# A change to a kernel

A Trainium2 kernel in raw Bass. Each change is traced through the code before it is run; then its result is given, and at the end why.

## The inputs

From the reference program:

~~~python
D_MODEL = 2048
BATCH = 1
SEQ = 256
DEPTH = 1
DEC_BATCH = 8
DEC_SEQ = 4
PAST_LEN = 256
PAGE_SIZE = 128
MIX_W = D_MODEL
HG_W = MIX_W // 2
SB_W = MIX_W - HG_W
HG_DK = 128
HG_HEADS = HG_W // HG_DK
HG_DV = HG_W // HG_HEADS
SB_DH = 128
SB_HEADS = SB_W // SB_DH
IN_W = 4 * HG_W + 3 * SB_W
HG_CHUNK = 64
SB_QBLOCK = 128
SB_SCALE = 1.0 / math.sqrt(SB_DH)
SB_BIAS_INIT = -6.0
N_GROUPS = 4
EXPERTS_PER_GROUP = 8
N_EXPERTS = N_GROUPS * EXPERTS_PER_GROUP
TOP_K = 2
EXPERT_FF = D_MODEL // 4
ALPHA = (2.0 * DEPTH) ** 0.25
BETA = (8.0 * DEPTH) ** -0.25
LN_EPS = 1e-5
RMS_EPS = 1e-6
kernel_name = 'hymba_hgrn2_stickbreak_hmoe_step'
~~~

The reference program's inputs, by name, type and shape:

~~~text
x_prompt: float32 [1, 256, 2048]
x_sample: float32 [8, 4, 2048]
cache_k: float32 [1, 20, 128, 8, 128]
cache_v: float32 [1, 20, 128, 8, 128]
state_hgrn: float32 [1, 8, 8, 128, 128]
page_table: int32 [8, 2]
c_prompt: float32 [1, 2048]
c_sample: float32 [8, 2048]
hg_lb_logits: float32 [2, 1024]
w_ada: float32 [1, 2048, 12288]
b_ada: float32 [1, 12288]
w_in: float32 [1, 2048, 7168]
hg_norm: float32 [1, 128]
sb_norm: float32 [1, 128]
sb_bias: float32 [1, 8]
w_o: float32 [1, 2048, 2048]
ln1_g: float32 [1, 2048]
ln1_b: float32 [1, 2048]
w_gr: float32 [1, 2048, 4]
b_gr: float32 [1, 4]
w_er: float32 [1, 2048, 4, 8]
b_er: float32 [1, 4, 8]
w_gate: float32 [1, 32, 2048, 512]
w_up: float32 [1, 32, 2048, 512]
w_down: float32 [1, 32, 512, 2048]
ln2_g: float32 [1, 2048]
ln2_b: float32 [1, 2048]
~~~

## The kernel

This version passes the check below. Parts that the changes do not touch are left out, as marked.

~~~python
from contextlib import ExitStack
import concourse.bass as bass
from concourse import mybir
F32 = mybir.dt.float32
I32 = mybir.dt.int32
U32 = mybir.dt.uint32
ACT = mybir.ActivationFunctionType
ALU = mybir.AluOpType
AX = mybir.AxisListType.X
P = 128
D = 2048
KC = D // P
TP, NSEQ, SS = 256, 8, 4
TS = NSEQ * SS
T = TP + TS
H = 8
R = 1 + NSEQ
PAST, PAGE = 256, 128
NPG = PAST // PAGE
# ... lines 20 to 23 left out
NG, NEG, NE, FF = 4, 8, 32, 512
NL = NG + NE
B = 64
NBLK = NE + (2 * T) // B - 1
CH = 32
SLOTS = 8
MOE_CHUNKS = 12
TILES = [(0, 128), (128, 128), (256, 32)]
# ... lines 32 to 38 stand in the diff
        def sem(name):
            return ctx.enter_context(nc.semaphore(name))
        ps = ctx.enter_context(nc.psum_tensor("ps", [P, 8, 512], F32))
        ring = sb("ring", [P, SLOTS, D])
        ident = sb("ident", [P, P])
        tri = sb("tri", [P, P])
        ones = sb("ones", [P, P])
# ... lines 46 to 48 left out
        strict4 = sb("strict4", [TS, TS])
# ... lines 50 to 64 left out
        epsr = sb("epsr", [P, 2])
# ... lines 66 to 69 left out
        arena = sb("arena", [P, ARENA])
        def area(at, *shape, parts=P):
            n = 1
            for s in shape:
                n *= s
            assert at + n <= ARENA, (at, shape)
            v = arena[0:parts, at:at + n]
            if len(shape) == 1:
                return v
            names = "abcde"[:len(shape)]
            return v.rearrange(f"p ({' '.join(names)}) -> p {' '.join(names)}",
                               **{k: s for k, s in zip(names, shape)})
# ... lines 82 to 122 left out
        qpad = area(TOK + 2048, 4, NSEQ, TS)
# ... lines 124 to 127 left out
        r2 = [area(13824 + T * i, T) for i in range(4)]
        mu = area(14976, T)
        rstd = area(15264, T)
        lt1 = area(15552, T)
# ... lines 132 to 138 stand in the diff
        xg = area(8192, D, parts=B)
        xgT = area(10240, KC, B)
        hid = area(11264, 256)
        hsil = area(11520, 256)
        hT = area(11776, 2, P)
# ... lines 144 to 162 stand in the diff
        u_ready, evac_act, evac_dve = sem("u_ready"), sem("evac_act"), sem("evac_dve")
        kout_pe, kout_evac = sem("kout_pe"), sem("kout_evac")
        (z_pe, z_dve, soft_act, sp_ready, c_pe, d_dve, a_ready, o_pe, o_evac) = (sem(n) for n in (
            "z_pe", "z_dve", "soft_act", "sp_ready", "c_pe", "d_dve", "a_ready", "o_pe", "o_evac"))
        kT_pe, kT_act, kT_dve, zr_pe, zr_dve, zt_pe, zt_dve = (
            sem(n) for n in ("kT_pe", "kT_act", "kT_dve", "zr_pe", "zr_dve", "zt_pe", "zt_dve"))
        ss_pe, ss_dve, ss_act = sem("ss_pe"), sem("ss_dve"), sem("ss_act")
        hg_pe, hg_dve, hg_act, vblk_ready, lb_dve, lb_act = (
            sem(n) for n in ("hg_pe", "hg_dve", "hg_act", "vblk_ready", "lb_dve", "lb_act"))
        kd_pe, kd_act, u_pe, u_dve = sem("kd_pe"), sem("kd_act"), sem("u_pe"), sem("u_dve")
        us_pe, us_dve, os_pe = sem("us_pe"), sem("us_dve"), sem("os_pe")
        qpad_ready, osr_dve, osr_pe, osm_dve = (sem(n) for n in ("qpad_ready", "osr_dve", "osr_pe", "osm_dve"))
        hgo_pe, hgo_act = sem("hgo_pe"), sem("hgo_act")
        nsq_act, nm_pe, nrs_act, nm_dve = sem("nsq_act"), sem("nm_pe"), sem("nrs_act"), sem("nm_dve")
        xa_ready, wo_dve, wo_act, st_pe = sem("xa_ready"), sem("wo_dve"), sem("wo_act"), sem("st_pe")
        ln_dve, rstd_act, x1_act, u2_dve = sem("ln_dve"), sem("rstd_act"), sem("x1_act"), sem("u2_dve")
        rt_pe, rt_dve, rt_act, tt_pe, tt_act = (sem(n) for n in ("rt_pe", "rt_dve", "rt_act", "tt_pe", "tt_act"))
        plan_ready, idx_ready = sem("plan_ready"), sem("idx_ready")
# ... lines 181 to 189 stand in the diff
        vm = rta(108, 3)
        gmax = rta(111, 3)
        gone = rta(114, 3, NG)
# ... lines 193 to 214 left out
        onesNE = rta(962, NE)
        rsel = [rta(994 + 192 * k, 3, B) for k in range(2)]
        NB1 = NBLK + 1
        bsel = [rta(1378 + 123 * k, 3, NB1) for k in range(2)]
        eid = rta(1624, NB1, parts=1)
        ecmp = area(13824, NB1, NE, parts=1)
        gate2 = sb("gate2", [P, 2, 3])
# ... lines 222 to 232 stand in the diff
        block = ctx.enter_context(nc.Block())
        def bc(ap, at, n):
            v = ap.unsqueeze(at)
            return v.to_broadcast([*v.shape[:at], n, *v.shape[at + 1:]])
        N_MIX, N_SQ, N_SV, N_V, N_WO = 2 * KC, 2 * KC + 96, 2 * KC + 112, 2 * KC + 128, 2 * KC + 136
        MIX = 3 * SLOTS
        def used(n):
            return SLOTS + n + 1
# ... lines 241 to 245 left out
        def _(sp):
            def put(n_wait, slot, src):
                sp.wait_ge(ring_used, n_wait)
                sp.dma_start(ring[:, slot, :], src).then_inc(slot_loaded[slot], 16)
            sp.dma_start(cin[:], cT.rearrange("p m r -> p (m r)")).then_inc(c_loaded, 16)
            sp.dma_start(pages[:], page_table[:]).then_inc(pages_loaded, 16)
# ... lines 252 to 265 left out
            sp.wait_ge(pages_loaded, 16)
            def put_pages(n, b, cache):
                sp.wait_ge(ring_used, n + 1)
                for pg in range(NPG):
                    i = b * NPG + pg
                    page = sp.value_load(pages[0:1, i:i + 1], min_val=0, max_val=NPHYS - 1)
                    sp.dma_start(ring[:, n % SLOTS, pg * 1024:(pg + 1) * 1024],
                                 cache[bass.ds(page, 1)].rearrange("g p n -> p (g n)")
# ... lines 274 to 276 left out
                put_pages(N_SV + 2 * c + 1, c, cache_k)
            for b in range(NSEQ):
                put_pages(N_V + b, b, cache_v)
# ... lines 280 to 303 stand in the diff
            sp.wait_ge(ssample_stored, H * 16)
            sp.wait_ge(u2_stored, 3 * 16)
            sp.wait_ge(out_stored, 3 * 16)
        @block.gpsimd
        def _(pool):
            count = [0]
            def link(ins):
                count[0] += 1
                ins.then_inc(pool_step, 1)
                pool.wait_ge(pool_step, count[0])
# ... lines 314 to 320 left out
            pool.dma_start(biasb[:], sb_bias.partition_broadcast(P)).then_inc(small_loaded, 16)
            pool.dma_start(ln1t[:], ln1[:]).then_inc(small_loaded, 16)
            pool.dma_start(wr[:], w_r[:]).then_inc(small_loaded, 16)
            pool.dma_start(br[:], b_r.partition_broadcast(P)).then_inc(small_loaded, 16)
            for j in range(4):
                pool.dma_start(bg2[32 * j:32 * j + 32, :], b_g2[j].partition_broadcast(32)).then_inc(small_loaded, 16)
# ... lines 327 to 363 left out
            pool.sem_inc(consts_ready, 1)
# ... lines 365 to 368 left out
            for h in range(H):
                if h >= 1:
                    pool.wait_ge(us_pe, 2 * h)
                nc.gpsimd.tensor_tensor(vblk, bc(tok[0:TS, 5, h * P:(h + 1) * P], 1, NSEQ),
                                        bc(seqmask[:], 2, P), ALU.mult).then_inc(vblk_ready, 1)
                pool.wait_ge(us_dve, 3 * (h + 1))
                pool.dma_start(s_s[:, h].rearrange("b p v -> p b v"), s0[h % 2]).then_inc(ssample_stored, 16)
                if h + 2 < H:
                    pool.wait_ge(ssample_stored, 16 * (h + 1))
                    pool.dma_start(s0[h % 2], state[:, h + 2].rearrange("b p v -> p b v")
                                   ).then_inc(s0_loaded[h % 2], 16)
                if h % 4 == 3:
                    pool.wait_ge(u_dve, 8 * (h // 4 + 1))
                    pool.dma_start(s_p[h - 3:h + 1].rearrange("h p v -> p h v"), shist[:, 7, :, :]
                                   ).then_inc(sprompt_stored, 16)
            for i, (t0, tn) in enumerate(TILES):
                pool.wait_ge(kout_evac, i + 1)
                dst = k_p[t0:t0 + tn, :] if i < 2 else k_s[:]
                pool.dma_start(dst, kstage[0:tn, i, :]).then_inc(k_stored, 16)
            pool.wait_ge(evac_act, 24)
            pool.wait_ge(evac_dve, 24)
            for i, (t0, tn) in enumerate(TILES):
                dst = v_p[t0:t0 + tn, :] if i < 2 else v_s[:]
                pool.dma_start(dst, tok[0:tn, i, :]).then_inc(v_stored, 16)
# ... lines 393 to 404 stand in the diff
            pool.wait_ge(plan_ready, 2)
            nblocks = pool.value_load(plan[0:1, NB1:NB1 + 1], min_val=0, max_val=NBLK)
            pool.wait_ge(u2_stored, 3 * 16)
            def gather(n):
                pool.wait_ge(idx_ready, n)
                pool.sem_inc(wait_carrier, 1)
                nc.gpsimd.indirect_dma_start(out=xg, out_offset=None, in_=u2_rows[:],
                                             in_offset=bass.IndirectOffsetOnAxis(idx1[:, 0:1], 0)
                                             ).then_inc(gathered, 16)
# ... lines 414 to 435 stand in the diff
            def ada_chunk(slot, is_loaded, t, freed):
                pe.wait_ge(slot_loaded[slot], is_loaded)
                if t == 0 and freed is not None:
                    pe.wait_ge(rows_copied, freed)
                for j in range(4):
                    last = mm(ps[32 * j:32 * j + 32, 0, :], silu_c[:, t, :], ring[:, slot, 512 * j:512 * (j + 1)],
                              start=(t == 0), stop=(t == KC - 1))
                last.then_inc(ring_used, 1)
# ... lines 444 to 450 left out
            def head_chunk(slot, bank):
# ... lines 452 to 454 left out
                last.then_inc(ring_used, 1)
            def row_chunk(slot, c):
# ... lines 457 to 461 left out
                last.then_inc(ring_used, 1)
            pe.sem_inc(ring_used, SLOTS)
            pe.sem_inc(hT_pe, 1)
# ... lines 465 to 508 left out
            for half in range(2):
# ... lines 510 to 525 left out
                for c in range(8):
# ... lines 527 to 536 left out
                    for h in range(4):
                        k = heads[h]
                        last = mm(ps[:, 2, P * h:P * (h + 1)], kdt[r0:r0 + CH, tt, h, :],
                                  tok[r0:r0 + CH, 3 + tt, P * k:P * (k + 1)], start=True, stop=True,
                                  tile_position=(r0, 0))
# ... lines 542 to 560 left out
                for pair in range(2):
                    if pair == 1:
                        pe.wait_ge(osr_dve, half + 1)
                        nc.tensor.transpose(ps[:, 3, P:2 * P], osr, ident[:]).then_inc(osr_pe, 1)
# ... lines 565 to 629 left out
            for h in range(H + 2):
# ... lines 631 to 675 left out
                if h == 5:
                    pe.wait_ge(ss_act, 2)
                    for b in range(NSEQ):
# ... lines 679 to 685 left out
                        last.then_inc(ring_used, 1)
# ... lines 687 to 696 left out
            for k in range(2 * H):
# ... lines 698 to 700 left out
                mm(ps[:, 2 + k % 2, 0:T], ones[:], sqo[k % 2], start=True, stop=True).then_inc(nm_pe, 1)
# ... lines 702 to 705 left out
            def sums(m):
                pe.wait_ge(wo_act, m + 1)
                mm(ps[:, 2, 0:T], ones[:], rT[:, m, :], start=(m == 0), stop=(m == KC - 1))
                mm(ps[:, 3, 0:T], ones[:], r2[m % 4], start=(m == 0), stop=(m == KC - 1)).then_inc(st_pe, 1)
            for m in range(KC):
# ... lines 711 to 717 left out
                last.then_inc(ring_used, 1)
# ... lines 719 to 722 left out
            pe.sem_inc(moe_used, SLOTS)
# ... lines 724 to 728 left out
            def turn_tokens(n, src):
                i, q = n // 4 % 3, n % 4
                t0, tn = TILES[i]
                if n >= 2:
                    pe.wait_ge(tt_act, n - 1)
# ... lines 734 to 743 left out
            pe.wait_ge(rt_dve, 1)
# ... lines 745 to 753 left out
            pe.wait_ge(rt_dve, 2)
# ... lines 755 to 759 left out
            pe.wait_ge(tt_act, 24)
            pe.sem_inc(moe_used, MOE_CHUNKS - SLOTS)
            pe.wait_ge(ss_dve, 5)
            pe.wait_ge(plan_ready, 2)
            nblocks = pe.value_load(plan[0:1, NB1:NB1 + 1], min_val=0, max_val=NBLK)
            def turn_rows(n):
                pe.wait_ge(gathered, n * 16)
                pe.sem_inc(wait_carrier, 1)
                for m in range(KC):
                    last = nc.tensor.transpose(ps[:, m // 8, B * (m % 8):B * (m % 8 + 1)], xg[:, P * m:P * (m + 1)],
                                               ident[0:B, 0:B])
                last.then_inc(x_turned, 1)
            turn_rows(1)
            for j in range(4):
                if j >= 1:
                    pe.wait_ge(g2_act, j)
                r = slice(32 * j, 32 * j + 32)
                mm(ps[:, 2, :], rowsel[r, 0:P], ada_rows[r, :], start=True, stop=True, tile_position=(32 * j, 0))
# ... lines 778 to 783 stand in the diff
                    for c in range(8):
                        pe.wait_ge(moe_loaded[c], i * 16 + 16)
                        for t in range(4):
                            for s in range(2):
                                last = mm(ps[B * s:B * (s + 1), 2 + c // 4, 0:256], xgT[:, 4 * (c % 4) + t, :],
                                          ring[:, c, 512 * t + 256 * s:512 * t + 256 * (s + 1)],
                                          start=(c % 4 == 0 and t == 0), stop=(c % 4 == 3 and t == 3))
# ... lines 791 to 801 stand in the diff
                            for s in range(2):
                                last = mm(ps[B * s:B * (s + 1), 5 + nn, :], hT[:, q % 2, B * (q // 2):B * (q // 2 + 1)],
# ... lines 804 to 809 stand in the diff
            count = [0]
            def link(ins):
                count[0] += 1
# ... lines 813 to 819 stand in the diff
                for c in range(0, SLOTS, 2):
                    act.wait_ge(ring_used, g * MIX + used(N_MIX + 3 * c + 2))
                    nc.scalar.copy(hf_hq[:, bass.ds(g * H + c, 1), :].rearrange("p a t -> p (a t)"),
                                   ps[:, 4 + c % 4, 0:T]).then_inc(evac_act, 1)
            def evacuate_head(dst, n, bank):
                act.wait_ge(ring_used, used(n))
                nc.scalar.copy(dst, ps[:, bank, 0:T]).then_inc(evac_act, 1)
            def evacuate_rows(n, slot):
                act.wait_ge(ring_used, used(n))
                for i, (t0, tn) in enumerate(TILES):
# ... lines 830 to 832 left out
            A(lbt[:, 2, :], lbt[:, 2, :], ACT.Exp).then_inc(lb_act, 1)
# ... lines 834 to 836 left out
            A(t1, hf, ACT.Exp, scale=-1.0).then_inc(hg_act, 1)
# ... lines 838 to 840 left out
            A(t1, t1, ACT.Ln).then_inc(hg_act, 1)
# ... lines 842 to 844 left out
            A(khat, t1, ACT.Exp, scale=-1.0).then_inc(hg_act, 1)
# ... lines 846 to 850 left out
            A(dec[:, :, 8:16], bs[:, :, :, SS - 1], ACT.Exp).then_inc(hg_act, 1)
            evacuate_head(hg[:, 4, :], N_G + 3 * 4, 4)
            act.wait_ge(hg_dve, 4)
            A(t1, t1, ACT.Exp).then_inc(hg_act, 1)
# ... lines 855 to 858 left out
            A(t1, hg, ACT.Exp, scale=-1.0).then_inc(hg_act, 1)
            evacuate_rows(N_MIX + 3 * MIX + 3 * 3 + 2, 3)
            for half in range(2):
# ... lines 862 to 868 left out
                nc.scalar.copy(kdts, ps[0:TS, 7, :].rearrange("p (h s) -> p h s", s=P)).then_inc(kd_act, 1)
# ... lines 870 to 876 left out
            act.wait_ge(sprompt_stored, 2 * 16)
            for c in range(SLOTS):
                if c == 3:
                    act.wait_ge(ssample_stored, H * 16)
# ... lines 881 to 888 left out
            for h in range(H + 1):
                if h < H:
# ... lines 891 to 896 left out
                    A(e, e, ACT.Ln, bias=1.0).then_inc(soft_act, 1)
                if h >= 1:
# ... lines 899 to 902 left out
                    A(aa[k % 2], zn[k % 2], ACT.Exp).then_inc(a_ready, 1)
                if h == 1:
# ... lines 905 to 910 left out
                    A(eN, eN, ACT.Ln, bias=1.0).then_inc(ss_act, 1)
                if h == 4:
# ... lines 913 to 916 left out
                    A(aN, dN, ACT.Exp).then_inc(ss_act, 1)
# ... lines 918 to 922 left out
            for k in range(2 * H + 1):
                if k < 2 * H:
                    if k >= 2:
                        act.wait_ge(nm_pe, k - 1)
                    A(sqo[k % 2], (hout if k < H else mixT)[:, k, :], ACT.Square).then_inc(nsq_act, 1)
                if k >= 1:
# ... lines 929 to 933 left out
                    A(rst[j % 2], rst[j % 2], ACT.Exp, scale=-0.5).then_inc(nrs_act, 1)
            for m in range(KC):
# ... lines 936 to 938 left out
                A(r2[m % 4], rT[:, m, :], ACT.Square).then_inc(wo_act, 1)
            act.wait_ge(ln_dve, 1)
            link(A(lt1, lt1, ACT.Ln, bias=epsr[:, 1:2]))
            A(rstd, lt1, ACT.Exp, scale=-0.5).then_inc(rstd_act, 1)
            for m in range(KC):
                act.wait_ge(ln_dve, 2 + m // 4)
                A(rT[:, m, :], rT[:, m, :], ACT.Identity, bias=ln1t[:, 1, m:m + 1], scale=ln1t[:, 0, m:m + 1]
# ... lines 946 to 948 left out
            nc.scalar.copy(lgT[:], ps[0:NL, 4, 0:T]).then_inc(rt_act, 1)
            for n in range(12):
                t0, tn = TILES[n // 4]
# ... lines 952 to 964 stand in the diff
                  ps[0:tn, 6 + n % 2, :].rearrange("t (m p) -> t m p", m=4), ACT.Copy, scale=ALPHA
                  ).then_inc(tt_act, 1)
            act.wait_ge(plan_ready, 2)
            nblocks = act.value_load(plan[0:1, NB1:NB1 + 1], min_val=0, max_val=NBLK)
# ... lines 969 to 975 stand in the diff
                nc.scalar.copy(g2p[:, 512 * j:512 * (j + 1)], ps[:, 2, :])
                nc.scalar.copy(g2s[0:TS, 512 * j:512 * (j + 1)], ps[0:TS, 3, :]).then_inc(g2_act, 1)
            with act.Fori(0, NBLK) as i:
                with act.If(i < nblocks):
                    act.wait_ge(moe_used, i * MOE_CHUNKS + (MOE_CHUNKS + 4))
                    act.wait_ge(hid_dve, i + 1)
# ... lines 982 to 1002 stand in the diff
            count = [0]
            def link(ins):
                count[0] += 1
                ins.then_inc(dve_step, 1)
# ... lines 1007 to 1013 stand in the diff
            link(v.reciprocal(ctmp[:], ctmp[:]))
            v.tensor_tensor(silu_c[:, :, 0:R], cin[:].rearrange("p (m r) -> p m r", r=R),
                            ctmp[:].rearrange("p (m r) -> p m r", r=R), ALU.mult).then_inc(silu_c_ready, 1)
# ... lines 1017 to 1019 left out
            v.tensor_tensor(lbt[:, 2, :], lbt[:, 1, :], lbt[:, 0, :], ALU.subtract).then_inc(lb_dve, 1)
            def copy_rows_out(n_used, turned, bias=None):
                dve.wait_ge(ring_used, n_used)
# ... lines 1023 to 1026 left out
                else:
                    v.tensor_tensor(ada_rows[:], ps[:, 0, :], bias, ALU.add).then_inc(rows_copied, 1)
            def add_bias(six):
                dve.wait_ge(rows_turned, six + 1)
                for c in range(4):
                    src = ps[:, 1, P * c:P * (c + 1)].rearrange("p (j r) -> p j r", j=4)[:, :, 0:R]
                    dst = adaT[:, bass.ds(six, 1)].rearrange("p a (j c) r -> p c (a j) r", j=4)[:, c]
                    bias = badaT[:, bass.ds(six, 1), :].rearrange("p a (j c) -> p c (a j)", j=4)[:, c]
# ... lines 1035 to 1051 left out
            with dve.Fori(0, 2) as g:
                for c in range(1, SLOTS, 2):
                    if c == 7:
                        copy_rows_out(g * MIX + used(N_MIX + 22), g + 2)
                    dve.wait_ge(ring_used, g * MIX + used(N_MIX + 3 * c + 2))
# ... lines 1057 to 1059 left out
            def evacuate_head(dst, n, bank):
                dve.wait_ge(ring_used, used(n))
                v.tensor_copy(dst, ps[:, bank, 0:T]).then_inc(evac_dve, 1)
            def evacuate_rows(n, slot):
                dve.wait_ge(ring_used, used(n))
# ... lines 1065 to 1191 left out
            for c in range(SLOTS + 1):
# ... lines 1193 to 1204 left out
                if c >= 1:
                    dve.wait_ge(zt_pe, c)
                    src = ps[:, 7, :].rearrange("p (g h t) -> p g h t", g=NPG, h=H)
                    v.tensor_copy(zP4[:, :, c - 1], src[:, :, :, SS * (c - 1):SS * c]).then_inc(zt_dve, 1)
            dve.wait_ge(hgo_pe, 4)
            for h in range(H + 2):
# ... lines 1211 to 1232 left out
                if h == 1:
                    dve.wait_ge(zt_dve, NSEQ)
                    dve.wait_ge(k_stored, 3 * 16)
                    bias = bc(bc(biasb[:], 1, NPG * NSEQ), 3, SS)
# ... lines 1237 to 1242 left out
                    v.tensor_tensor(zN, zN, bc(biasb[0:TS, :], 2, TS), ALU.add).then_inc(ss_dve, 1)
                if h == 2:
# ... lines 1245 to 1248 left out
                    v.tensor_tensor(sN, sN, bc(strict4[:], 1, H), ALU.mult).then_inc(ss_dve, 1)
                if h == 4:
# ... lines 1251 to 1254 left out
                    v.tensor_tensor(dN.rearrange("p h t -> p (h t)"), zN.rearrange("p h t -> p (h t)"),
                                    ps[0:TS, 0, 0:TS * H], ALU.subtract).then_inc(ss_dve, 1)
# ... lines 1257 to 1263 left out
            for k in range(2 * H):
                dve.wait_ge(nrs_act, k + 1)
                w = normw[:, k // H:k // H + 1]
                src = (hout if k < H else mixT)[:, k, :]
# ... lines 1268 to 1273 left out
            for m in range(KC):
                dve.wait_ge(ring_used, used(N_WO + m))
# ... lines 1276 to 1291 left out
            for q in range(4):
                part = rT[:, 4 * q:4 * q + 4, :]
                v.tensor_tensor(part, part, bc(rstd, 1, 4), ALU.mult).then_inc(ln_dve, 1)
# ... lines 1295 to 1336 left out
            v.tensor_tensor(both, oh[0], oh[1], ALU.add).then_inc(rt_dve, 1)
# ... lines 1338 to 1348 left out
            v.tensor_copy(plan[0:1, NB1:NB1 + 1], cum[0:1, NE - 1:NE]).then_inc(plan_ready, 1)
            link(v.tensor_copy(rank, ps[:, 2, 0:3 * NE].rearrange("p (i e) -> p i e", e=NE)))
            v.memset(gslot[:], 0.0)
            for k in range(2):
# ... lines 1353 to 1358 left out
                link(v.tensor_tensor(tmp32, oh[k], bc(base, 1, 3), ALU.mult))
                link(v.tensor_reduce(blk, tmp32, AX, ALU.add))
                link(v.tensor_tensor(blk, blk, blkr, ALU.add))
                link(v.scalar_tensor_tensor(gslot[:, k, :], blk, float(B), sl, ALU.mult, ALU.add))
                if k == 0:
                    link(v.tensor_tensor(tokid[:], tokid[:], vm, ALU.mult))
                for i in range(3):
                    v.tensor_scalar(rsel[k][:, i, :], iotab[:], sl[:, i:i + 1], None, ALU.is_equal)
                    last = v.tensor_scalar(bsel[k][:, i, :], iotab[:, 0:NB1], blk[:, i:i + 1], tokid[:, i:i + 1],
                                           ALU.is_equal, ALU.mult)
# ... lines 1369 to 1375 stand in the diff
            link(v.tensor_reduce(gw, gexp, AX, ALU.add))
            link(v.tensor_scalar(tmp3, m2, 1.0, None, ALU.add))
# ... lines 1378 to 1384 stand in the diff
                    dve.wait_ge(sil_act, i + 1)
                    dve.wait_ge(moe_used, i * MOE_CHUNKS + (MOE_CHUNKS + 8))
                    dve.wait_ge(hT_pe, i + 1)
# ... lines 1388 to 1412 stand in the diff
    from concourse.bass_utils import run_bass_kernel_spmd
    a = {k: np.asarray(x) for k, x in inputs.items()}
    def feature_major(x):
        return np.ascontiguousarray(x.reshape(-1, P, KC).transpose(1, 2, 0))
    w_ada = a["w_ada"][0].reshape(P, KC, 6, D)
    perm = w_ada.reshape(P, KC, 6, P, KC).transpose(2, 1, 0, 4, 3).reshape(6, KC, P, D)
    ada = np.concatenate([perm[:5], w_ada[:, :, 5].transpose(1, 0, 2)[None]])
    b_ada = a["b_ada"][0].reshape(6, D)
# ... lines 1421 to 1430 left out
    arrays = {
# ... lines 1432 to 1449 left out
        "w_gate": a["w_gate"][0], "w_up": a["w_up"][0], "w_down": a["w_down"][0],
    }
    arrays = {k: np.ascontiguousarray(x) for k, x in arrays.items()}
    outs = {"y_p": (TP, D), "y_s": (TS, D), "k_p": (TP, 1024), "v_p": (TP, 1024), "s_p": (H, P, P),
            "k_s": (TS, 1024), "v_s": (TS, 1024), "s_s": (NSEQ, H, P, P)}
    nc = bacc.Bacc("TRN2", target_bir_lowering=False, num_devices=1)
    aps = {k: nc.dram_tensor(k, x.shape, mybir.dt.from_np(x.dtype), kind="ExternalInput").ap()
# ... lines 1457 to 1463 stand in the diff
            r["k_p"].reshape(1, 1, TP, H, P), r["v_p"].reshape(1, 1, TP, H, P), r["s_p"].reshape(1, 1, H, P, P),
            r["k_s"].reshape(1, NSEQ, SS, H, P), r["v_s"].reshape(1, NSEQ, SS, H, P),
            r["s_s"].reshape(1, NSEQ, H, P, P))
~~~

## The check

Each version is built for the chip and then run in the instruction-level simulator with its race detector on. The run must end, and the outputs must be finite and agree with the reference within bounds. A version can fail by a data race, a semaphore race, a deadlock, NaN or inf, wrong values, a read of memory that it has not written, or a refusal by the build. The simulator fills memory that was never written with NaN and refuses most reads of bytes that still belong to an earlier tile.

## Change 1, to the kernel above

~~~diff
--- before.py
+++ after.py
@@ -32,7 +32,7 @@
 NEG_BIG = -1.0e30
 def layer(nc, xT, cT, w_ada, b_adaT, b_g2, w_in, w_o, w_r, b_r, lb_logits, norms, sb_bias,
           ln1, ln2, cache_k, cache_v, page_table, state, w_gate, w_up, w_down,
-          y_p, y_s, k_p, v_p, s_p, k_s, v_s, s_s, u2_rows, y_rows):
+          y_p, y_s, k_p, v_p, s_p, k_s, v_s, s_s, u2_rows):
     with ExitStack() as ctx:
         def sb(name, shape, dt=F32):
             return ctx.enter_context(nc.sbuf_tensor(name, shape, dt))
@@ -132,7 +132,6 @@
         u2T = area(4608, KC, T)
         urow = [area(16384 + 2048 * i, D) for i in range(3)]
         RT = 28700
-        zeros = area(24576, D)
         lgT = area(15840, T, parts=NL)
         mslot = [area(0 + D * i, D) for i in range(4)]
         xres = area(22528, 3, D)
@@ -144,19 +143,21 @@
         yout = area(12032, 1024)
         g2p = area(13056, D)
         g2s = area(15104, D)
-        ln2b = area(17152, 2, D)
-        ya = [area(0, D), area(2048, D), area(4096, D)]
-        yb = [area(6144, D), area(8192, D), area(10240, D)]
+        moe_out = [area(17152, D), area(19200, D), area(28700, D)]
+        where = area(21248, 4, T)
+        spread = area(30748, T)
+        spread1 = area(31036, T)
+        diag = area(13824, 4, 3, P)
+        ln2b = ring[:, 0:2, :]
         slot_loaded = [sem(f"slot_loaded{i}") for i in range(SLOTS)]
         moe_loaded = [sem(f"moe_loaded{i}") for i in range(MOE_CHUNKS)]
         ring_used = sem("ring_used")
         moe_used = sem("moe_used")
         (x_loaded, c_loaded, small_loaded, late_loaded, pages_loaded, xa_loaded, k_stored, v_stored, sprompt_stored,
-         ssample_stored, u2_stored, gathered, y_stored, out_stored) = (sem(n) for n in (
+         ssample_stored, u2_stored, gathered, spec_loaded, out_stored) = (sem(n) for n in (
              "x_loaded", "c_loaded", "small_loaded", "late_loaded", "pages_loaded", "xa_loaded", "k_stored", "v_stored",
-             "sprompt_stored", "ssample_stored", "u2_stored", "gathered", "y_stored", "out_stored"))
+             "sprompt_stored", "ssample_stored", "u2_stored", "gathered", "spec_loaded", "out_stored"))
         s0_loaded = [sem(f"s0_loaded{i}") for i in range(2)]
-        fin_gather = [sem(f"fin_gather{i}") for i in range(3)]
         pool_step, dve_step, act_step = sem("pool_step"), sem("dve_step"), sem("act_step")
         consts_ready, expc_ready, silu_c_ready = sem("consts_ready"), sem("expc_ready"), sem("silu_c_ready")
         rows_copied, rows_turned, ada_ready = sem("rows_copied"), sem("rows_turned"), sem("ada_ready")
@@ -181,9 +182,10 @@
         x_turned, x_copied = sem("x_turned"), sem("x_copied")
         sil_act, hid_dve, hT_pe, hT_dve, y_evac = (sem(n) for n in ("sil_act", "hid_dve", "hT_pe", "hT_dve", "y_evac"))
         g2_pe, g2_act = sem("g2_pe"), sem("g2_act")
-        zeros_ready, y_zeroed = sem("zeros_ready"), sem("y_zeroed")
+        diag_ready, where_pe, spread_ready, comb_pe, sum_dve = (
+            sem(n) for n in ("diag_ready", "where_pe", "spread_ready", "comb_pe", "sum_dve"))
         wait_carrier = sem("wait_carrier")
-        fin_dve, fin_act = sem("fin_dve"), sem("fin_act")
+        fin_dve, fin_act, fin_pool = sem("fin_dve"), sem("fin_act"), sem("fin_pool")
         def rta(at, *shape, parts=P):
             return area(RT + at, *shape, parts=parts)
         lg = rta(0, 3, NL)
@@ -222,11 +224,12 @@
         tokid = sb("tokid", [P, 3])
         iotab = sb("iotab", [P, B])
         rev4 = sb("rev4", [P, NEG])
-        rowidx = sb("rowidx", [P, 2, 3], I32)
+        slotid = sb("slotid", [P, 2])
+        shift = sb("shift", [P, 3])
         gslot = sb("gslot", [P, 2, 3])
         bnst = sb("bnst", [P, 4, 6])
-        bnag = sb("bnag", [P, 2])
-        rs1 = sb("rs1", [P, 1])
+        bnag = sb("bnag", [P, 3, 2])
+        rs1 = sb("rs1", [P, 3])
         plan = sb("plan", [1, NB1 + 1], I32)
         idxs = sb("idxs", [B, NB1], I32)
         idx1 = sb("idx1", [B, 1], I32)
@@ -280,24 +283,38 @@
             with sp.Fori(0, 2) as g:
                 for c in range(SLOTS):
                     put(g * SLOTS + (N_WO + c + 1), c, w_o[bass.ds(g, 1), c].rearrange("g p n -> p (g n)"))
+            def put_expert(e, c, signal):
+                dst = ring[:, c, :] if c < SLOTS else mslot[c - SLOTS]
+                if c < 8:
+                    w, q = (w_gate, w_up)[c // 4], c % 4
+                    src = w[bass.ds(e, 1)].rearrange("e (p t) n -> p (e t) n", p=P)[:, 4 * q:4 * q + 4, :]
+                    dst = dst.rearrange("p (t n) -> p t n", t=4)
+                else:
+                    q = c - 8
+                    src = w_down[bass.ds(e, 1)].rearrange("e f n -> (e f) n")[P * q:P * (q + 1), :]
+                sp.dma_start(dst, src).then_inc(signal, 16)
+            for c in range(MOE_CHUNKS):
+                if c < SLOTS:
+                    sp.wait_ge(ring_used, used(N_WO + 8 + c))
+                if c == SLOTS + 2:
+                    sp.wait_ge(tt_act, 12)
+                put_expert(0, c, spec_loaded)
             sp.wait_ge(plan_ready, 1)
             nblocks = sp.value_load(plan[0:1, NB1:NB1 + 1], min_val=0, max_val=NBLK)
-            with sp.Fori(0, NBLK) as i:
+            first = sp.value_load(plan[0:1, 0:1], min_val=0, max_val=NE - 1)
+            sp.wait_ge(spec_loaded, MOE_CHUNKS * 16)
+            with sp.If(first < 1):
+                for c in range(MOE_CHUNKS):
+                    sp.sem_inc(moe_loaded[c], 16)
+            with sp.If(first > 0):
+                for c in range(MOE_CHUNKS):
+                    put_expert(first, c, moe_loaded[c])
+            with sp.Fori(1, NBLK) as i:
                 with sp.If(i < nblocks):
                     e = sp.value_load(plan[0:1, bass.ds(i, 1)], min_val=0, max_val=NE - 1)
                     for c in range(MOE_CHUNKS):
-                        dst = ring[:, c, :] if c < SLOTS else mslot[c - SLOTS]
-                        if c < 8:
-                            w, q = (w_gate, w_up)[c // 4], c % 4
-                            src = w[bass.ds(e, 1)].rearrange("e (p t) n -> p (e t) n", p=P)[:, 4 * q:4 * q + 4, :]
-                            dst = dst.rearrange("p (t n) -> p t n", t=4)
-                        else:
-                            q = c - 8
-                            src = w_down[bass.ds(e, 1)].rearrange("e f n -> (e f) n")[P * q:P * (q + 1), :]
                         sp.wait_ge(moe_used, i * MOE_CHUNKS + (c + 1))
-                        sp.dma_start(dst, src).then_inc(moe_loaded[c], 16)
-            sp.wait_ge(y_stored, nblocks * 32 + 32)
-            sp.sem_inc(wait_carrier, 1)
+                        put_expert(e, c, moe_loaded[c])
             sp.wait_ge(k_stored, 3 * 16)
             sp.wait_ge(v_stored, 3 * 16)
             sp.wait_ge(sprompt_stored, 2 * 16)
@@ -393,12 +410,8 @@
             pool.wait_ge(o_pe, H)
             pool.wait_ge(ss_pe, 4)
             pool.dma_start(xa, xT[:]).then_inc(xa_loaded, 16)
-            g.memset(zeros, 0.0).then_inc(zeros_ready, 1)
             pool.wait_ge(xa_loaded, 16)
             nc.gpsimd.tensor_scalar(xa, xa, ALPHA, 0.0, ALU.mult, ALU.add).then_inc(xa_ready, 1)
-            pool.wait_ge(zeros_ready, 1)
-            pool.dma_start(y_rows.rearrange("(n p) d -> p n d", p=P), bc(zeros, 1, NBLK * B // P)
-                           ).then_inc(y_zeroed, 16)
             for i, (t0, tn) in enumerate(TILES):
                 pool.wait_ge(tt_act, 4 * (i + 1))
                 pool.dma_start(u2_rows[t0:t0 + tn, :], urow[i][0:tn, :]).then_inc(u2_stored, 16)
@@ -414,22 +427,22 @@
             nc.gpsimd.tensor_copy(idx1[:], idxs[:, 0:1]).then_inc(idx_ready, 1)
             pool.wait_ge(tt_act, 24)
             gather(1)
-            pool.dma_start(ln2b, ln2.partition_broadcast(P)).then_inc(late_loaded, 16)
             with pool.Fori(0, NBLK) as i:
                 with pool.If(i < nblocks):
                     pool.wait_ge(gathered, i * 16 + 16)
                     nc.gpsimd.tensor_copy(idx1[:], idxs[:, bass.ds(i + 1, 1)]).then_inc(idx_ready, 1)
                     pool.wait_ge(x_turned, i + 1)
                     gather(i + 2)
-            pool.wait_ge(y_stored, nblocks * 32 + 32)
+            pool.wait_ge(moe_used, nblocks * MOE_CHUNKS + SLOTS)
             pool.wait_ge(gathered, nblocks * 16 + 16)
-            pool.wait_ge(x_copied, nblocks + 1)
             pool.sem_inc(wait_carrier, 1)
-            for i, (t0, tn) in enumerate(TILES):
-                for k, dst in enumerate((ya, yb)):
-                    nc.gpsimd.indirect_dma_start(out=dst[i][0:tn, :], out_offset=None, in_=y_rows[:],
-                                                 in_offset=bass.IndirectOffsetOnAxis(rowidx[0:tn, k, i:i + 1], 0)
-                                                 ).then_inc(fin_gather[i], 16)
+            pool.dma_start(ln2b, ln2.partition_broadcast(P)).then_inc(late_loaded, 16)
+            pool.wait_ge(late_loaded, 16)
+            for i in range(2):
+                pool.wait_ge(fin_act, 2 * i + 2)
+                w = moe_out[i]
+                link(nc.gpsimd.tensor_tensor(w, w, ln2b[:, 0, :], ALU.mult))
+                nc.gpsimd.tensor_tensor(w, w, ln2b[:, 1, :], ALU.add).then_inc(fin_pool, 1)
         @block.tensor
         def _(pe):
             mm = nc.tensor.matmul
@@ -778,6 +791,13 @@
                 mm(ps[0:TS, 3, :], rowsel[r, P:P + TS], ada_rows[r, :], start=True, stop=True,
                    tile_position=(32 * j, 0)).then_inc(g2_pe, 1)
             pe.wait_ge(g2_act, 4)
+            pe.wait_ge(diag_ready, 1)
+            for v in range(4):
+                for i, (t0, tn) in enumerate(TILES):
+                    last = mm(ps[:, 2 + v, t0:t0 + tn], ones[0:tn, :], diag[0:tn, v, i, 0:tn], start=True, stop=True)
+            last.then_inc(where_pe, 1)
+            pe.wait_ge(spread_ready, 1)
+            pe.wait_ge(tt_act, 24)
             with pe.Fori(0, NBLK) as i:
                 with pe.If(i < nblocks):
                     pe.wait_ge(x_copied, i + 1)
@@ -791,11 +811,12 @@
                         last.then_inc(moe_used, 1)
                     turn_rows(i + 2)
                     pe.wait_ge(hid_dve, i + 2)
+                    pe.wait_ge(sum_dve, i * 6 + 2)
+                    pe.sem_inc(wait_carrier, 1)
                     for cb in range(2):
                         last = nc.tensor.transpose(ps[:, 4, P * cb:P * (cb + 1)], hid[:, P * cb:P * (cb + 1)], ident[:])
                     last.then_inc(hT_pe, 1)
                     pe.wait_ge(hT_dve, i + 1)
-                    pe.wait_ge(y_evac, i * 2 + 2)
                     for q in range(4):
                         pe.wait_ge(moe_loaded[8 + q], i * 16 + 16)
                         for nn in range(2):
@@ -804,6 +825,19 @@
                                           mslot[q][:, 1024 * s + 512 * nn:1024 * s + 512 * (nn + 1)],
                                           start=(q == 0), stop=(q == 3))
                         last.then_inc(moe_used, 1)
+                    pe.wait_ge(y_evac, i * 2 + 2)
+                    pe.wait_ge(spread_ready, i + 2)
+                    pe.sem_inc(wait_carrier, 1)
+                    for j in range(6):
+                        t0, tn = TILES[j // 2]
+                        pe.wait_ge(sum_dve, i * 6 + (j + 1))
+                        pe.sem_inc(wait_carrier, 1)
+                        for r in range(2):
+                            rows = slice(B * r, B * (r + 1))
+                            last = mm(ps[0:tn, ((5, 6), (7, 4))[j % 2][r], :], spread[rows, t0:t0 + tn],
+                                      yout[rows, 512 * (j % 2):512 * (j % 2 + 1)], start=True, stop=True,
+                                      tile_position=(B * r, 0))
+                        last.then_inc(comb_pe, 1)
         @block.scalar
         def _(act):
             A = nc.scalar.activation
@@ -813,7 +847,6 @@
                 ins.then_inc(act_step, 1)
                 act.wait_ge(act_step, count[0])
             act.sem_inc(evac_act, 2)
-            act.sem_inc(y_stored, 32)
             act.wait_ge(c_loaded, 16)
             A(ctmp[:], cin[:], ACT.Exp, scale=-1.0).then_inc(expc_ready, 1)
             with act.Fori(0, 2) as g:
@@ -952,13 +985,11 @@
                 act.wait_ge(tt_pe, n + 1)
                 nc.scalar.copy(urow[n // 4][0:tn, 512 * (n % 4):512 * (n % 4 + 1)], ps[0:tn, 6 + n % 2, :]
                                ).then_inc(tt_act, 1)
-            act.wait_ge(rt_dve, 3)
+            act.wait_ge(rt_dve, 1)
             A(gexp, gexp, ACT.Exp)
             A(m2, m2, ACT.Exp).then_inc(rt_act, 1)
             for n in range(12, 24):
                 i, q = n // 4 - 3, n % 4
-                if n == 12:
-                    act.wait_ge(y_zeroed, 16)
                 tn = TILES[i][1]
                 act.wait_ge(tt_pe, n + 1)
                 A(xres[0:tn, i, :].rearrange("t (p m) -> t m p", m=KC)[:, 4 * q:4 * q + 4, :],
@@ -969,7 +1000,6 @@
             def copy_rows(n):
                 act.wait_ge(x_turned, n)
                 nc.scalar.copy(xgT, ps[:, 0:2, :].rearrange("p a (m s) -> p (a m) s", s=B)).then_inc(x_copied, 1)
-            act.wait_ge(y_zeroed, 16)
             copy_rows(1)
             for j in range(4):
                 act.wait_ge(g2_pe, j + 1)
@@ -982,21 +1012,21 @@
                     A(hsil, ps[:, 2, 0:256], ACT.Silu).then_inc(sil_act, 1)
                     copy_rows(i + 2)
                     act.wait_ge(moe_used, i * MOE_CHUNKS + 2 * MOE_CHUNKS)
-                    act.wait_ge(y_stored, i * 32 + 32)
                     nc.scalar.copy(yout[:, 0:512], ps[:, 5, :]).then_inc(y_evac, 1)
-                    act.wait_ge(y_evac, i * 2 + 4)
-                    for s in range(2):
-                        act.dma_start(y_rows[bass.ds(i * B, B), 1024 * s:1024 * (s + 1)],
-                                      yout[B * s:B * (s + 1), :]).then_inc(y_stored, 16)
             for i, (t0, tn) in enumerate(TILES):
-                act.wait_ge(fin_gather[i], 32)
-                A(ya[i][0:tn, :], ya[i][0:tn, :], ACT.Copy, scale=gate2[0:tn, 0, i:i + 1]).then_inc(fin_act, 1)
+                w = moe_out[i][0:tn, :]
                 act.wait_ge(fin_dve, 2 * i + 1)
-                link(A(rs1[0:tn, :], bnag[0:tn, 1:2], ACT.Ln, bias=epsr[0:tn, 1:2]))
-                A(rs1[0:tn, :], rs1[0:tn, :], ACT.Exp, scale=-0.5).then_inc(fin_act, 1)
+                link(A(rs1[0:tn, i:i + 1], bnag[0:tn, i, 1:2], ACT.Ln, bias=epsr[0:tn, 1:2]))
+                A(rs1[0:tn, i:i + 1], rs1[0:tn, i:i + 1], ACT.Exp, scale=-0.5).then_inc(fin_act, 1)
                 act.wait_ge(fin_dve, 2 * i + 2)
+                A(w, w, ACT.Identity, bias=shift[0:tn, i:i + 1], scale=rs1[0:tn, i:i + 1]).then_inc(fin_act, 1)
+            for i, (t0, tn) in ((0, TILES[0]), (2, TILES[2]), (1, TILES[1])):
+                if i < 2:
+                    act.wait_ge(fin_pool, i + 1)
+                else:
+                    act.wait_ge(fin_dve, 7)
                 dst = y_p[t0:t0 + tn, :] if i < 2 else y_s[:]
-                act.dma_start(dst, yb[i][0:tn, :]).then_inc(out_stored, 16)
+                act.dma_start(dst, moe_out[i][0:tn, :]).then_inc(out_stored, 16)
         @block.vector
         def _(dve):
             v = nc.vector
@@ -1007,7 +1037,7 @@
                 dve.wait_ge(dve_step, count[0])
             dve.sem_inc(evac_dve, 2)
             dve.sem_inc(hid_dve, 1)
-            dve.sem_inc(y_evac, 2)
+            dve.sem_inc(sum_dve, 2)
             link(v.memset(silu_c[:], 0.0))
             dve.wait_ge(expc_ready, 1)
             link(v.tensor_scalar(ctmp[:], ctmp[:], 1.0, None, ALU.add))
@@ -1369,7 +1399,6 @@
                 if k == 0:
                     link(last)
             last.then_inc(rt_dve, 1)
-            v.tensor_copy(rowidx[:], gslot[:]).then_inc(rt_dve, 1)
             dve.wait_ge(rt_pe, 4)
             v.tensor_copy(idxs[:], ps[0:B, 4, 0:NB1]).then_inc(plan_ready, 1)
             dve.wait_ge(rt_act, 2)
@@ -1378,7 +1407,19 @@
             link(v.tensor_tensor(gw, gw, tmp3, ALU.mult))
             link(v.reciprocal(gate2[:, 0, :], gw))
             link(v.tensor_tensor(gate2[:, 1, :], gate2[:, 0, :], m2, ALU.mult))
+            for n, col in enumerate((gslot[:, 0, :], gslot[:, 1, :], gate2[:, 0, :], gate2[:, 1, :])):
+                for i in range(3):
+                    last = v.tensor_scalar(diag[:, n, i, :], ident[:], col[:, i:i + 1], None, ALU.mult)
+            last.then_inc(diag_ready, 1)
+            link(v.tensor_scalar(slotid[:, 1:2], tokid[:, 0:1], float(B), -float(B), ALU.is_ge, ALU.mult))
+            v.tensor_tensor(slotid[:, 0:1], slotid[:, 1:2], tokid[:, 0:1], ALU.add)
+            dve.wait_ge(u2_stored, 3 * 16)
+            for i in range(3):
+                v.memset(moe_out[i], 0.0)
+            dve.wait_ge(where_pe, 1)
+            v.tensor_copy(where, ps[:, 2:6, 0:T]).then_inc(spread_ready, 1)
             dve.wait_ge(plan_ready, 2)
+            dve.wait_ge(spread_ready, 1)
             nblocks = dve.value_load(plan[0:1, NB1:NB1 + 1], min_val=0, max_val=NBLK)
             with dve.Fori(0, NBLK) as i:
                 with dve.If(i < nblocks):
@@ -1388,25 +1429,44 @@
                     v.tensor_tensor(hid, hsil, ps[:, 3, 0:256], ALU.mult).then_inc(hid_dve, 1)
                     dve.wait_ge(hT_pe, i + 2)
                     v.tensor_copy(hT, ps[:, 4, 0:256].rearrange("p (c s) -> p c s", s=P)).then_inc(hT_dve, 1)
+                    v.scalar_tensor_tensor(spread1, where[:, 0, :], slotid[:, 0:1], where[:, 2, :],
+                                           ALU.is_equal, ALU.mult)
+                    link(v.scalar_tensor_tensor(spread, where[:, 1, :], slotid[:, 0:1], where[:, 3, :],
+                                                ALU.is_equal, ALU.mult))
+                    v.tensor_scalar(slotid[:, 0:1], slotid[:, 0:1], float(B), None, ALU.add)
+                    v.tensor_tensor(spread, spread, spread1, ALU.add).then_inc(spread_ready, 1)
                     dve.wait_ge(moe_used, i * MOE_CHUNKS + 2 * MOE_CHUNKS)
-                    dve.wait_ge(y_stored, i * 32 + 32)
                     v.tensor_copy(yout[:, 512:1024], ps[:, 6, :]).then_inc(y_evac, 1)
-            dve.wait_ge(late_loaded, 16)
+                    for j in range(6):
+                        tn = TILES[j // 2][1]
+                        dve.wait_ge(comb_pe, i * 6 + (j + 1))
+                        w = moe_out[j // 2][0:tn, :].rearrange("p (r n) -> p r n", r=2)[:, :, 512 * (j % 2):
+                                                                                        512 * (j % 2 + 1)]
+                        if j % 2 == 0:
+                            v.tensor_tensor(w, w, ps[0:tn, 5:7, :], ALU.add).then_inc(sum_dve, 1)
+                        else:
+                            v.tensor_tensor(w[:, 0], w[:, 0], ps[0:tn, 7, :], ALU.add)
+                            v.tensor_tensor(w[:, 1], w[:, 1], ps[0:tn, 4, :], ALU.add).then_inc(sum_dve, 1)
             dve.wait_ge(g2_act, 4)
             for i, (t0, tn) in enumerate(TILES):
-                w = yb[i][0:tn, :]
-                dve.wait_ge(fin_act, 2 * i + 1)
-                link(v.scalar_tensor_tensor(w, w, gate2[0:tn, 1, i:i + 1], ya[i][0:tn, :], ALU.mult, ALU.add))
+                w = moe_out[i][0:tn, :]
+                if i == 0:
+                    dve.wait_ge(sum_dve, nblocks * 6 + 2)
+                    dve.sem_inc(wait_carrier, 1)
                 link(v.tensor_tensor(w, w, (g2p if i < 2 else g2s)[0:tn, :], ALU.mult))
                 link(v.tensor_tensor(w, w, xres[0:tn, i, :], ALU.add))
                 for q in range(4):
                     last = v.bn_stats(bnst[0:tn, q, :], w[:, 512 * q:512 * (q + 1)])
                 link(last)
-                v.bn_aggr(bnag[0:tn, :], bnst[0:tn, :, :].rearrange("p q s -> p (q s)")).then_inc(fin_dve, 1)
-                dve.wait_ge(fin_act, 2 * i + 2)
-                link(v.tensor_scalar(w, w, bnag[0:tn, 0:1], rs1[0:tn, :], ALU.subtract, ALU.mult))
-                link(v.tensor_tensor(w, w, ln2b[0:tn, 0, :], ALU.mult))
-                v.tensor_tensor(w, w, ln2b[0:tn, 1, :], ALU.add).then_inc(fin_dve, 1)
+                v.bn_aggr(bnag[0:tn, i, :], bnst[0:tn, :, :].rearrange("p q s -> p (q s)")).then_inc(fin_dve, 1)
+                dve.wait_ge(fin_act, 2 * i + 1)
+                v.scalar_tensor_tensor(shift[0:tn, i:i + 1], bnag[0:tn, i, 0:1], -1.0, rs1[0:tn, i:i + 1],
+                                       ALU.mult, ALU.mult).then_inc(fin_dve, 1)
+            dve.wait_ge(fin_act, 6)
+            dve.wait_ge(late_loaded, 16)
+            w = moe_out[2][0:TS, :]
+            link(v.tensor_tensor(w, w, ln2b[0:TS, 0, :], ALU.mult))
+            v.tensor_tensor(w, w, ln2b[0:TS, 1, :], ALU.add).then_inc(fin_dve, 1)
 def kernel(**inputs):
     import numpy as np
     import concourse.bacc as bacc
@@ -1457,7 +1517,6 @@
            for k, x in arrays.items()}
     aps |= {k: nc.dram_tensor(k, s, F32, kind="ExternalOutput").ap() for k, s in outs.items()}
     aps["u2_rows"] = nc.dram_tensor("u2_rows", (T, D), F32, kind="Internal").ap()
-    aps["y_rows"] = nc.dram_tensor("y_rows", (NBLK * B, D), F32, kind="Internal").ap()
     layer(nc, **aps)
     r = run_bass_kernel_spmd(nc, [arrays], core_ids=[0]).results[0]
     return (r["y_p"].reshape(1, TP, D), r["y_s"].reshape(NSEQ, SS, D),
~~~

### Trace

1. Hunks in order.
 - `y_rows` leaves the argument list and the DRAM tensors.
 - Arena: `zeros`, `ya`, `yb` go. New are `moe_out`, `where`, `spread`, `spread1`, `diag`; `ln2b` moves to ring slots 0 and 1.
 - Semaphores: `y_stored`, `fin_gather`, `zeros_ready`, `y_zeroed` go; `spec_loaded`, `diag_ready`, `where_pe`, `spread_ready`, `comb_pe`, `sum_dve`, `fin_pool` come.
 - Small tensors: `rowidx` is replaced by `slotid` and `shift`; `bnag` and `rs1` get one part per tile.
 - SP: expert 0 is loaded speculatively on `spec_loaded`; the loop starts at 1.
 - Pool: zeroing and final gathers go; `ln2b` loads late; Pool scales tiles 0 and 1.
 - PE: 12 `where` matmuls into banks 2 to 5, and 6 combine steps per block in banks 5, 6, 7, 4.
 - ACT: `rt_dve` wait 3 becomes 1, y DMAs go, the final normalisation moves here.
 - DVE: `diag`, `slotid`, memset of `moe_out`, `where` copy, `spread` per block, sums, new tail.

2. Speculative loads: does `spec_loaded`, shared by 12 DMAs, release anything early? The only wait is `MOE_CHUNKS * 16` = 192, the full total, so a mixed partial count cannot pass. Ring slot c waits `used(N_WO + 8 + c)`, the last read of that slot by the w_o matmuls. `mslot[2]` is 4096 to 6144 and meets `u2T` (4608 to 9216); `tt_act` 12 covers the first twelve turned tiles. What lives at 0 to 4608 is in lines left out, so `mslot[0:2]` stays undecided.

3. The two branches: with `first` = 0, each `moe_loaded[c]` gets 16 from `sem_inc`; otherwise 16 from the DMA. PE waits `i * 16 + 16`, so block 0 needs 16 and block 1 needs 32. The reload of slots happens before PE's first reading, since PE waits on `moe_loaded`, not `spec_loaded`.

4. Arena spans of the new names.
 - `moe_out[0]` 17152 to 19200, `moe_out[1]` 19200 to 21248, `where` 21248 + 4*288 = 22400, below `xres` at 22528. The overlap with `urow` (16384 to 22528) is guarded by `dve.wait_ge(u2_stored, 3 * 16)`.
 - `moe_out[2]` is 28700 to 30748, over the router scratch. PE's reads there are behind `rt_pe` 4, ACT's behind `rt_act` 2, and DVE's gate reads come earlier on DVE, each followed by a `link` wait.
 - `spread1` ends at 31324. `ARENA` is in a line left out, so its assert cannot be checked.
 - `diag = area(13824, 4, 3, P)` holds 4*3*128 = 1536 words, 13824 to 15360.
 - `g2p = area(13056, D)` is 13056 to 15104, and `g2s = area(15104, D)` starts at 15104. Thus `diag` lies on `g2p` for 13824 to 15104 and on `g2s` for the last 256 words, the latter in 32 partitions.

5. Is that overlap separated in time? ACT writes `g2p[:, 512 * j:512 * (j + 1)]`: j = 0 covers 13056 to 13568 (clear), j = 1 covers 13568 to 14080 (hits `diag`), j = 2 to 14592, j = 3 to 15104. DVE writes `diag` in twelve `tensor_scalar`s ending in `diag_ready`. Waits before ACT's copies: `plan_ready` 2, `x_turned` 1, `g2_pe` j+1. The second `plan_ready` increment is on the `idxs` copy, which DVE issues before the gates and before `diag`, so it says nothing of `diag`.

6. Could PE carry the order? PE's g2 matmuls follow `plan_ready` 2, `turn_rows(1)` (which needs `gathered` 16) and `g2_act`. Its `pe.wait_ge(diag_ready, 1)` stands after `pe.wait_ge(g2_act, 4)`, hence after all four ACT copies. Pool's `gather(1)` waits `tt_act` 24, `u2_stored`, `idx_ready` and `plan_ready`; none comes from DVE after `diag`. In the other direction DVE's waits before `diag` are `rt_pe` 4 and `rt_act` 2, both earlier than the copies; its `g2_act` wait comes only in the tail. So a DVE write and an ACT write to the same SBUF bytes have no order either way. The Trainium skill's architecture page says engines run in parallel and synchronise only through semaphores, and calls unsynchronised access to the same memory a hazard.

7. Would the values survive either schedule? If `diag` is written first, which is likely because ACT must still await the turned gather, then j = 1 to 3 overwrite it, and PE forms `where` from gate rows rather than slots. If `diag` is written last, `g2p` is spoiled for `v.tensor_tensor(w, w, (g2p if i < 2 else g2s)...`. Each order damages a live buffer, so wrong values would follow as well.

8. Remaining places: `where` matmuls use banks 2 to 5, columns up to 288 of 512. ACT's reads of banks 2 and 3 end by `g2_act` 4, and DVE's copy precedes `spread_ready` 1, awaited by PE. No bank is shared at once.

9. Combine counts: `sum_dve` starts at 2 and gains 6 per block. For i = 0, j = 0 needs 1, j = 1 needs 2, j = 2 needs 3, which is the sum of j = 0 and frees banks 5 and 6. Middle block i = 1: the transpose into bank 4 needs 8 = 2 + 6, so all of block 0 is summed. The last block follows the same form, and DVE's tail awaits `nblocks * 6 + 2`. `spread_ready` i + 2 matches one from `where` plus one per block; no cycle appears.

10. `spread` and `yout` reuse: DVE awaits the sixth `comb_pe` of block i before the next `spread`; ACT's next `yout` write awaits the next block's `moe_used`, which PE raises after its combines. The order closes through PE's in-order matmuls.

11. Slots and tail: is the `ln2b` DMA safe? Pool waits `moe_used` at `nblocks * 12 + 8`; 12 initial credits plus (nblocks - 1)*12 + 8 means chunk 7 of the last block has been read. `mslot` is separate from the ring. ACT's output order awaits `fin_pool` 1, `fin_dve` 7 and `fin_pool` 2: three tiles give `fin_dve` 6 and the last add gives 7.

12. Weighing: the unordered writes to `diag` and `g2p` exist on every schedule, before the block loop, and the race detector is expected to meet them before any output is compared. Wrong values are the consequence behind it. The unseen `ARENA` and the contents at 0 to 4608 are lesser risks. The forecast is a data race.

Verdict before the run: it fails with a data race (chance of passing: 4 in 100).

### Result

The version failed with a data race.

~~~text
RaceCondition: Single-core race (core 0)
WRITE(arena) without proper synchronization with prior op WRITE(arena) which is DVE instruction #542, but this WRITE is only synchronized with DVE instructions through #526.
Prior Instruction I-5847 : DVE TensorScalarPtr out=[dt.float32@arena_set+15104:[[31488, 128], [1, 128]]] in=[dt.float32@ident_set:[[128, 128], [1, 128]], dt.float32@gate2_set+4:[[6, 128], [1, 1]]] op0=AluOpType.mult reverse0=False op1=AluOpType.bypass reverse1=False apply_transpose=False is_tensor_scalar_addr=False is_scalar_tensor_tensor=False is_tensor_tensor_scan=False negate_second_output=False 
Current Instruction I-4698 : ACT TensorCopy out=[dt.float32@arena_set+15104:[[31488, 32], [1, 512]]] in=[dt.float32@ps_set+1536:[[4096, 32], [1, 512]]]  update:S[g2_act]++1
~~~

## Trying a fix

Steps 4 to 6 found this. DVE #542 writes `diag[:, 3, 1, :]`, at 13824 + 10 * 128 = 15104; ACT's first `g2s` copy starts there, ordered only through DVE #526. The copies must follow the `where` matmuls, so PE must issue those first, protecting both buffers.

~~~diff
--- before.py
+++ after.py
@@ -784,4 +784,10 @@
                 last.then_inc(x_turned, 1)
             turn_rows(1)
+            pe.wait_ge(diag_ready, 1)
+            for v in range(4):
+                for i, (t0, tn) in enumerate(TILES):
+                    last = mm(ps[:, 2 + v, t0:t0 + tn], ones[0:tn, :], diag[0:tn, v, i, 0:tn], start=True, stop=True)
+            last.then_inc(where_pe, 1)
+            pe.wait_ge(spread_ready, 1)
             for j in range(4):
                 if j >= 1:
@@ -792,10 +798,4 @@
                    tile_position=(32 * j, 0)).then_inc(g2_pe, 1)
             pe.wait_ge(g2_act, 4)
-            pe.wait_ge(diag_ready, 1)
-            for v in range(4):
-                for i, (t0, tn) in enumerate(TILES):
-                    last = mm(ps[:, 2 + v, t0:t0 + tn], ones[0:tn, :], diag[0:tn, v, i, 0:tn], start=True, stop=True)
-            last.then_inc(where_pe, 1)
-            pe.wait_ge(spread_ready, 1)
             pe.wait_ge(tt_act, 24)
             with pe.Fori(0, NBLK) as i:
~~~

Each ACT copy waits for `g2_pe`, now raised after `diag_ready` and the `where` matmuls, so `diag` is written and read before being overwritten. Waiting for `spread_ready` 1 frees banks 2 to 5 for the g2 matmuls. DVE needs no `g2_act` before that increment, so no cycle forms. Counts and space stay unchanged. A second fault hidden in the combine loop, the tail or the early `mslot` loads is the main risk. Chance of passing: 77 in 100.

The patched version failed with a data race.

~~~text
RaceCondition: Single-core race (core 0)
READ(arena) without proper synchronization with prior op WRITE(arena) which is DVE instruction #569, but this READ is only synchronized with DVE instructions through #566.
Prior Instruction I-5891 : DVE TensorScalarPtr out=[dt.float32@arena_set+30748:[[31488, 128], [1, 288]]] in=[dt.float32@arena_set+21536:[[31488, 128], [1, 288]], dt.float32@slotid_set:[[2, 128], [1, 1]], dt.float32@arena_set+22112:[[31488, 128], [1, 288]]] op0=AluOpType.is_equal reverse0=False op1=AluOpType.mult reverse1=False apply_transpose=False is_tensor_scalar_addr=False is_scalar_tensor_tensor=True is_tensor_tensor_scan=False negate_second_output=False  update:S[dve_step]++1
[cut]
~~~

### A second try, on top of the first

The first race is gone; its fault hid a second. DVE #569 is block 1's write of `spread` (30748): from #542, the eleventh `diag` write, six more lead to the `where` copy at #549, sixteen per block make block 0 end at #565, and `hid` is #566. The reader is cut; likely it is block 1's add into `spread`, since `hT_pe` gives DVE exactly #566. The change put `link` inside `dve.Fori`. Its `count[0]` is fixed at build time, so from block 1 on `dve_step` already meets the wait. The surplus also lets `link` waits in DVE's tail pass early. Repair needs a count growing per block and no loop increments on `dve_step`: a separate semaphore, awaited at i + 1, supplies both. No other printed runtime loop holds a `link`.

~~~diff
--- before.py
+++ after.py
@@ -183,6 +183,6 @@
         sil_act, hid_dve, hT_pe, hT_dve, y_evac = (sem(n) for n in ("sil_act", "hid_dve", "hT_pe", "hT_dve", "y_evac"))
         g2_pe, g2_act = sem("g2_pe"), sem("g2_act")
-        diag_ready, where_pe, spread_ready, comb_pe, sum_dve = (
-            sem(n) for n in ("diag_ready", "where_pe", "spread_ready", "comb_pe", "sum_dve"))
+        diag_ready, where_pe, spread_ready, comb_pe, sum_dve, spread_step = (
+            sem(n) for n in ("diag_ready", "where_pe", "spread_ready", "comb_pe", "sum_dve", "spread_step"))
         wait_carrier = sem("wait_carrier")
         fin_dve, fin_act, fin_pool = sem("fin_dve"), sem("fin_act"), sem("fin_pool")
@@ -1432,6 +1432,7 @@
                     v.scalar_tensor_tensor(spread1, where[:, 0, :], slotid[:, 0:1], where[:, 2, :],
                                            ALU.is_equal, ALU.mult)
-                    link(v.scalar_tensor_tensor(spread, where[:, 1, :], slotid[:, 0:1], where[:, 3, :],
-                                                ALU.is_equal, ALU.mult))
+                    v.scalar_tensor_tensor(spread, where[:, 1, :], slotid[:, 0:1], where[:, 3, :],
+                                           ALU.is_equal, ALU.mult).then_inc(spread_step, 1)
+                    dve.wait_ge(spread_step, i + 1)
                     v.tensor_scalar(slotid[:, 0:1], slotid[:, 0:1], float(B), None, ALU.add)
                     v.tensor_tensor(spread, spread, spread1, ALU.add).then_inc(spread_ready, 1)
~~~

Block i raises `spread_step` to i + 1, so the wait returns only after that block's `spread` write, covering the earlier `spread1` write too. Without loop increments, `dve_step` matches its build-time count in the tail for any `nblocks`. DVE awaits its own earlier instruction, so no cycle arises. One semaphore is added, likely within the limit. Code beyond block 1 and the tail have not yet run, so a third fault remains possible. Chance of passing: 80 in 100.

The patched version passed the check.

The passing run confirms both patches together; neither was tested alone with the other fault absent, and the patched version was not run on a chip. The patch cures both faults and keeps the whole change. It gives up the freedom of the g2 matmuls and ACT's copies to run beside the `diag` writes. Moving `diag` to 11264 to 12800, behind `tt_act` 24, might also serve; left-out lines decide that.

## Why change 1 failed

The deciding rule comes from the Trainium skill's architecture page: engines run in parallel and synchronise only through semaphores. Before the change `diag` did not exist, and no printed DVE write into the words of `g2p` and `g2s` came after the signals that ACT awaits before its copies. A chip would be harmed. With `diag` written first, ACT overwrites it before PE reads it; written last, it spoils the adaptive rows used at the end. The wrong values themselves were not run.

The second fault has its own rule. Where a runtime loop raises a semaphore on each trip and does not reset it, a wait in it for a fixed count orders only the first trip's increment; on later trips the semaphore has already passed that count, so the awaited value has to grow with the loop variable. Before the change no printed runtime loop held a `link`. The Trainium skill's VectorE page says that the DRAIN does not make a same-engine read after a write safe. The second fault was not run on a chip either.

The trace in hindsight. The forecast was right; steps 4 to 6 decided it. Step 7 is incomplete in "j = 1 to 3 overwrite it": `j = 0` does too, through `g2s`, whose first copy spans 15104 to 15616 and is in the reported pair. The message's row stride of 31488 settles the `ARENA` doubt, since `spread1` ends at 31324. The loads into `mslot[0:2]`, left open on unseen lines in step 2, are unchanged in the patched version, which passed.

The trace missed `link` inside DVE's `Fori`. Step 9 checked the counts that grow with i, but no step checked the wait value that is fixed when the kernel is built. The run of the first try met that race in block 1. The reader was cut from its message, so that the add is the reader is inferred from the counts.

To carry over. When a new scratch area shares arena words with an older buffer, check that the last read of the first occupant precedes, through semaphores, the signal that lets another engine write the second; a wait placed after that write does not order it. In a runtime loop that does not reset its semaphores, check also that each wait for an increment made on every trip has a count that grows with the trip, helpers such as `link` included. A wait for an event that happens once may keep a fixed count.
